# A change to a kernel

A Trainium2 kernel in raw Bass. Each change is traced through the code before it is run; then its result is given, and at the end why.

## The inputs

From the reference program:

~~~python
D_MODEL = 1024
BATCH = 1
SEQ = 256
DEPTH = 1
GDN_HEADS = 8
GDN_DK = 128
GDN_DV = 128
GDN_CONV = 4
GDN_CHUNK = 64
NSA_HEADS = 8
NSA_GROUPS = 2
NSA_DH = 128
CMP_BLOCK = 32
CMP_STRIDE = 16
CMP_HIDDEN = 256
SEL_BLOCK = 64
SEL_TOPN = 16
WINDOW = 512
NSA_Q_BLOCK = 32
FORCE_BONUS = 1000.0
REL_BUCKETS = 32
REL_MAX_DIST = 1024
FFN_HIDDEN = ((8 * D_MODEL + 3 * 256 - 1) // (3 * 256)) * 256
NORM_EPS = 1e-6
GDN_QK_W = GDN_HEADS * GDN_DK
GDN_V_W = GDN_HEADS * GDN_DV
NSA_W = NSA_HEADS * NSA_DH
NSA_KV_W = NSA_GROUPS * NSA_DH
IN_SPLITS = (GDN_QK_W, GDN_QK_W, GDN_V_W, GDN_V_W, GDN_HEADS, GDN_HEADS,
             NSA_W, 6 * NSA_KV_W, 3 * NSA_HEADS, 2 * D_MODEL)
IN_WIDTH = sum(IN_SPLITS)
kernel_name = "hybrid_gdn_nsa_gated_merge_swiglu"
_drawn_inputs = setup_inputs
def setup_inputs(seed: int = 0) -> dict:
    key = jax.random.key(seed)
    ks = jax.random.split(key, 21)
    L = DEPTH
    f32 = jnp.float32
    def nrm(k, shape, scale):
        return jax.random.normal(k, shape, f32) * scale
    dt = jnp.exp(jax.random.uniform(ks[5], (L, GDN_HEADS), f32, math.log(1e-3), math.log(1e-1)))
    return {
        "x": nrm(ks[0], (BATCH, SEQ, D_MODEL), 1.0),
        "norm1_w": 1.0 + nrm(ks[1], (L, D_MODEL), 0.02),
        "w_in": nrm(ks[2], (L, D_MODEL, IN_WIDTH), D_MODEL ** -0.5),
        "conv_w": nrm(ks[3], (L, GDN_CONV, 2 * GDN_QK_W + GDN_V_W), GDN_CONV ** -0.5),
        "a_log": jnp.log(jax.random.uniform(ks[4], (L, GDN_HEADS), f32, 1.0, 16.0)),
        "dt_bias": dt + jnp.log(-jnp.expm1(-dt)),
        "gdn_norm_w": 1.0 + nrm(ks[6], (L, GDN_DV), 0.02),
        "cmp_pe": nrm(ks[7], (L, 2, CMP_BLOCK, NSA_DH), 0.02),
        "cmp_w1": nrm(ks[8], (L, 2, CMP_BLOCK * NSA_DH, CMP_HIDDEN), (CMP_BLOCK * NSA_DH) ** -0.5),
        "cmp_w2": nrm(ks[9], (L, 2, CMP_HIDDEN, NSA_DH), CMP_HIDDEN ** -0.5),
        "q_norm_w": 1.0 + nrm(ks[10], (L, NSA_DH), 0.02),
        "k_norm_w": 1.0 + nrm(ks[11], (L, 3, NSA_DH), 0.02),
        "rel_bias": nrm(ks[12], (REL_BUCKETS, NSA_HEADS), 0.5),
        "w_proj_a": nrm(ks[13], (L, GDN_V_W, D_MODEL), GDN_V_W ** -0.5),
        "w_proj_b": nrm(ks[14], (L, NSA_W, D_MODEL), NSA_W ** -0.5),
        "w_out": nrm(ks[15], (L, D_MODEL, D_MODEL), D_MODEL ** -0.5),
        "norm2_w": 1.0 + nrm(ks[16], (L, D_MODEL), 0.02),
        "w_gate": nrm(ks[17], (L, D_MODEL, FFN_HIDDEN), D_MODEL ** -0.5),
        "w_up": nrm(ks[18], (L, D_MODEL, FFN_HIDDEN), D_MODEL ** -0.5),
        "w_down": nrm(ks[19], (L, FFN_HIDDEN, D_MODEL), FFN_HIDDEN ** -0.5),
    }
def setup_inputs(seed=0):
    import zlib
    import numpy as np
    out = dict(_drawn_inputs(seed))
    spreads = {}
    factors = {'norm1_w': 4.28,
     'gdn_norm_w': 8.0,
     'cmp_pe': 43.521,
     'q_norm_w': 8.0,
     'k_norm_w': 8.0,
     'norm2_w': 13.517,
     'rel_bias': 4.98}
    for name, (base, spread) in spreads.items():
        noise = np.random.default_rng([zlib.crc32(name.encode()), seed]).standard_normal(out[name].shape)
        drawn = base * np.exp(spread * noise) if base else spread * noise
        out[name] = jnp.asarray(drawn.astype(out[name].dtype))
    for name, factor in factors.items():
        out[name] = (out[name] * factor).astype(out[name].dtype)
    return out
~~~

## The kernel

This version passes the check below. Parts that the changes do not touch are left out, as marked.

~~~python
import math
from contextlib import ExitStack
import concourse.bass as bass
import numpy as np
from concourse import mybir
D_MODEL, SEQ = 1024, 256
HEADS, DH = 8, 128
GROUPS = 2
CMP_BLOCK, CMP_STRIDE, CMP_HIDDEN = 32, 16, 256
NCMP = SEQ // CMP_STRIDE - CMP_BLOCK // CMP_STRIDE + 1
CONV = 4
REL_BUCKETS, REL_MAX_DIST = 32, 1024
FFN = ((8 * D_MODEL + 3 * 256 - 1) // (3 * 256)) * 256
EPS = 1e-6
P = 128
TT = SEQ // P
KT = D_MODEL // P
CW = 256
LEVELS = int(math.log2(P))
NEG = -1e30
GQ, GK, GV, GZ = (i * D_MODEL for i in range(4))
GA = 4 * D_MODEL
NQ = GA + 2 * HEADS
NKV = NQ + D_MODEL
KV_W = GROUPS * DH
NGATE = NKV + 6 * KV_W
MGATE = NGATE + 3 * HEADS
NSMALL = 2 * HEADS + 3 * HEADS
ROW_N1, ROW_N2, ROW_GDN, ROW_QN, ROW_KN, ROW_PE = 0, KT, 2 * KT, 2 * KT + 1, 2 * KT + 2, 2 * KT + 5
NROWS = ROW_PE + 2 * CMP_BLOCK
def weight_chunks():
    out = [("gk", i) for i in range(4)] + [("gq", i) for i in range(4)] + [("gv", i) for i in range(4)]
    out += [("kc", 0), ("vc", 0)] + [("cmpk", i) for i in range(4)] + [("nq", i) for i in range(4)]
    out += [("ks", 0)] + [("cmpv", i) for i in range(4)] + [("vs", 0), ("kw", 0), ("vw", 0)] + [("gz", i) for i in range(4)]
    out += [("mga", 0), ("mga", 1), ("pa", 0), ("mga", 2), ("pa", 1), ("mga", 3), ("pa", 2), ("pa", 3)]
    for i in range(4):
        out += [("mgb", i), ("pb", i)]
    out += [("wo", i) for i in range(4)]
    nf = FFN // P
    for j in range(nf // 2):
        out += [("gu", 2 * j), ("gu", 2 * j + 1)]
        if j >= 1:
            out += [("dn", j - 1)]
    out += [("dn", nf // 2 - 1)]
    return out
CHUNKS = weight_chunks()
AT = {k: n for n, k in enumerate(CHUNKS)}
TOKEN_MAJOR = ("ks", "vs", "kw", "vw", "wo")
NO_BANK = ("cmpk", "cmpv", "dn")
COPIED = ("gk", "gq", "gv", "nq", "ks", "vs", "kw", "vw", "kc", "vc")
UNSPLIT = ("cmpk", "cmpv")
BANK_USE, COPY_NO = {}, {}
for _n, (_k, _i) in enumerate(CHUNKS):
    if _k not in NO_BANK:
        BANK_USE[_n] = len(BANK_USE)
    if _k in COPIED:
        COPY_NO[_n] = len(COPY_NO)
BANK_USER = {u: n for n, u in BANK_USE.items()}
SPLIT = [n for n, (k, _) in enumerate(CHUNKS) if k not in UNSPLIT]
SPLIT_NO = {n: s for s, n in enumerate(SPLIT)}
LAST_OF_KIND = (("pb", 3), ("wo", 3))
SUB = 16
NSUB = P // SUB
FIRST_LEVEL = int(math.log2(SUB))
STAGES = ["row", "kt", "vt", "knT", "gram", "kq", "m1t", "at"]
BEFORE_SOLVE, SOLVE_AFTER, SOLVE_GAP = len(STAGES), 5, 13
# ... lines 67 to 69 left out
NB = 4
GRING = 3
def stage_use(name, b):
    return NB * STAGES.index(name) + b
FIRST_STAGE_SLOT = AT["gv", 3] + 1
UNITS = [(h, t) for h in range(HEADS) for t in range(TT)]
FIRST_UNIT_SLOT = AT["gz", 1]
def slot_stages(n, half):
    if (n, half) == (AT["mga", 0], 1):
        return ["ot"]
    i = 2 * (n - FIRST_STAGE_SLOT) + half
    if BEFORE_SOLVE <= i < BEFORE_SOLVE + SOLVE_GAP:
        return []
    i -= SOLVE_GAP if i >= BEFORE_SOLVE else 0
    return [STAGES[i]] if 0 <= i < len(STAGES) - 1 else []
def slot_solves(n, half):
    return 2 * (n - FIRST_STAGE_SLOT) + half == BEFORE_SOLVE + SOLVE_AFTER
W2_K, TURN_KC, LOGITS_C, TURN_PC, W2_V, TURN_KS, TURN_KW = 0, 1, 2, 3, 7, 8, 9
MISC_SLOTS = {W2_K: (AT["nq", 1], 0), TURN_KC: (AT["nq", 2], 0), LOGITS_C: (AT["cmpv", 1], 1),
# ... lines 89 to 91 left out
def slot_misc(n, half):
    return [m for m, where in MISC_SLOTS.items() if where == (n, half)]
def slot_units(n, half):
    i = 2 * (n - FIRST_UNIT_SLOT) + half
    return [i] if 0 <= i < len(UNITS) + 3 else []
def hybrid_block(nc, x, norm1_w, w_in, conv_w, a_log, dt_bias, gdn_norm_w, cmp_pe, cmp_w1, cmp_w2,
# ... lines 98 to 100 left out
    ALU, ACT, AX = mybir.AluOpType, mybir.ActivationFunctionType, mybir.AxisListType
    ctx = ExitStack()
    with ctx:
        KB = 1024
        base = 16512
        cursor = [base]
        def at(name, addr, shape, dt=f32):
            return nc.alloc_sbuf_tensor_at(name, shape, dt, offset=addr)
        def take(nbytes):
            a = cursor[0]
            cursor[0] += (nbytes + 31) // 32 * 32
            return a
        def own(name, shape, dt=f32):
            n = int(np.prod(shape[1:])) * (1 if dt == u8 else 4)
            return at(name, take(n), shape, dt)
        NRAW, NSPL = 3, 2
        raw = [own(f"raw{i}", [P, KT, CW]) for i in range(NRAW)]
        w_hi = [own(f"w_hi{i}", [P, KT, CW], f32r) for i in range(NSPL)]
        w_lo = [own(f"w_lo{i}", [P, KT, CW], f32r) for i in range(NSPL)]
        h_hi, h_lo = own("h_hi", [P, KT, SEQ], f32r), own("h_lo", [P, KT, SEQ], f32r)
        yb_at = take(16 * KB)
        yb_hi, yb_lo = at("yb_hi", yb_at, [P, KT, SEQ], f32r), at("yb_lo", yb_at + 8 * KB, [P, KT, SEQ], f32r)
        cmp_raw = at("cmp_raw", yb_at, [P, 2, GROUPS, SEQ])
        flat = at("flat", yb_at + 4 * KB, [P, CMP_BLOCK, 32])
        sel4 = at("sel4", yb_at + 8 * KB, [P, 32])
        key_tok = at("key_tok", yb_at + 12 * KB, [P, 2, 4, DH])
        pcT = at("pcT", yb_at, [NCMP, 16, P])
        arena = take(72 * KB)
        def ar(i, name, shape=(P, 16, P), dt=f32, off=0):
            return at(name, arena + i * 8 * KB + off, list(shape), dt)
        kT, qT, vT, kn, ET, AXb, ATb, Db, DTb = (ar(i, n) for i, n in enumerate(
            ["kT", "qT", "vT", "kn", "ET", "AXb", "ATb", "Db", "DTb"]))
        x_sb = ar(0, "x_sb", (P, TT, D_MODEL))
        xn_sb = ar(1, "xn_sb", (P, TT, D_MODEL))
        cin = [ar(5, f"cin{i}", (P, 2, SEQ + 8), off=i * 2112) for i in range(2)]
        cacc = [ar(6, f"cacc{i}", (P, 2, SEQ), off=i * 2 * KB) for i in range(2)]
        cth = [ar(6, f"cth{i}", (P, 2, SEQ), off=(2 + i) * 2 * KB) for i in range(2)]
        csq = [ar(7, f"csq{i}", (P, 2, SEQ), off=i * 2 * KB) for i in range(2)]
        ya_hi, ya_lo = ar(5, "ya_hi", (P, KT, SEQ), f32r), ar(6, "ya_lo", (P, KT, SEQ), f32r)
        mix = ar(7, "mix", (P, KT, SEQ))
        mix_hi, mix_lo = ar(3, "mix_hi", (P, KT, SEQ), f32r), ar(4, "mix_lo", (P, KT, SEQ), f32r)
        x1 = ar(0, "x1", (P, TT, D_MODEL))
        x1n = ar(1, "x1n", (P, TT, D_MODEL))
        sg = [ar(2, f"sg{i}", (P, SEQ), off=i * KB) for i in range(2)]
        gu = [ar(2, f"gu{i}", (P, SEQ), off=(2 + i) * KB) for i in range(2)]
        g_hi = [ar(8, f"g_hi{i}", (P, SEQ), f32r, off=i * KB) for i in range(4)]
        g_lo = [ar(8, f"g_lo{i}", (P, SEQ), f32r, off=(4 + i) * KB) for i in range(4)]
        out_sb = ar(1, "out_sb", (P, TT, D_MODEL))
        pmix = ar(8, "pmix", (P, 2, SEQ))
        z_at = cursor[0]
        zsT = own("zsT", [P, HEADS, SEQ])
        cmp2 = at("cmp2", z_at, [P, 2, 2, DH])
        kc = at("kc", z_at + 2 * KB, [NCMP, GROUPS, DH])
        pc = at("pc", z_at + 3 * KB, [P, HEADS, TT, NCMP])
        pcm = at("pcm", z_at + 4 * KB, [P, HEADS, TT])
        pcs = at("pcs", z_at + 4 * KB + 64, [P, HEADS, TT])
        sub_m = at("sub_m", z_at + 5 * KB, [P, SUB * SUB])
        sub_t = at("sub_t", z_at + 6 * KB, [P, SUB * SUB])
        sub_tt = at("sub_tt", z_at + 7 * KB, [P, SUB * SUB])
        nqT = own("nqT", [P, HEADS, SEQ])
        bias_up = at("bias_up", cursor[0] - 8 * KB, [P, HEADS, SEQ])
        bias_g = own("bias_g", [P, HEADS, SEQ])
        ksT, kwT = own("ksT", [P, GROUPS, SEQ]), own("kwT", [P, GROUPS, SEQ])
# ... lines 164 to 205 left out
        ps = [ctx.enter_context(nc.psum_tensor(f"ps{i}", [P, 512], f32)) for i in range(8)]
# ... lines 207 to 209 left out
        def sem(name):
            return ctx.enter_context(nc.semaphore(name))
        raw_in = [sem(f"raw_in{i}") for i in range(NRAW)]
        hi_done, lo_done = sem("hi_done"), sem("lo_done")
        half_done = sem("half_done")
# ... lines 215 to 223 left out
        tr_ready, h_hi_done, h_lo_done = sem("tr_ready"), sem("h_hi_done"), sem("h_lo_done")
# ... lines 225 to 229 left out
        et_ready, kf_ready, ss_ready, on_ready = (sem(n) for n in (
            "et_ready", "kf_ready", "ss_ready", "on_ready"))
        sub_out, sub_in, solved, sub_back, diag_in = (sem(n) for n in (
            "sub_out", "sub_in", "solved", "sub_back", "diag_in"))
        small_raw, small_mm = sem("small_raw"), sem("small_mm")
        o_ready, of_ready, zt, zs_done = sem("o_ready"), sem("of_ready"), sem("zt"), sem("zs_done")
        nq_sq = sem("nq_sq")
        key_in, key_n = sem("key_in"), sem("key_n")
        flat_done = sem("flat_done")
        m_pe, m_out = sem("m_pe"), sem("m_out")
        hid_raw, hid_mm, hid_th, hid_done, pc_s, pc_e = (sem(n) for n in ("hid_raw", "hid_mm", "hid_th", "hid_done", "pc_s", "pc_e"))
        l_mm, s_done, e_done, p_done, t_mm, t_out, v_mm, v_out = (sem(n) for n in (
            "l_mm", "s_done", "e_done", "p_done", "t_mm", "t_out", "v_mm", "v_out"))
        ya_hi_done, ya_lo_done, yb_hi_done, yb_lo_done = (sem(n) for n in ("ya_hi_done", "ya_lo_done", "yb_hi_done", "yb_lo_done"))
        mg_done, pa_done, pb_read, mix_done, mix_hi_done, mix_lo_done = (sem(n) for n in (
            "mg_done", "pa_done", "pb_read", "mix_done", "mix_hi_done", "mix_lo_done"))
        x1_done, sg_done, gu_done, g_hi_done, g_lo_done, fin = (sem(n) for n in (
            "x1_done", "sg_done", "gu_done", "g_hi_done", "g_lo_done", "fin"))
        def wait_bank(eng, n):
            if n not in BANK_USE or BANK_USE[n] < 2:
                return
            m = BANK_USER[BANK_USE[n] - 2]
            kind, i = CHUNKS[m]
            if kind in COPIED:
                eng.wait_ge(copied, COPY_NO[m] + 1)
            elif kind in ("mga", "mgb"):
                eng.wait_ge(mg_done, i + 1 + (4 if kind == "mgb" else 0))
            else:
                eng.wait_ge({"gz": zs_done, "pa": pa_done, "pb": pb_read, "wo": x1_done, "gu": gu_done}[kind], i + 1)
        def chunk_source(n):
            kind, i = CHUNKS[n]
            wide = lambda w, c: w.rearrange("(k p) n -> p k n", p=P)[:, :, c:c + CW]
            first = {"gk": GK, "gq": GQ, "gv": GV, "gz": GZ, "nq": NQ, "kc": NKV, "vc": NKV + KV_W, "ks": NKV + 2 * KV_W,
                     "vs": NKV + 3 * KV_W, "kw": NKV + 4 * KV_W, "vw": NKV + 5 * KV_W, "mga": MGATE, "mgb": MGATE + D_MODEL}
            if kind in first:
                return [(slice(0, CW), wide(w_in[0], first[kind] + i * CW))]
            if kind in ("pa", "pb", "wo"):
                return [(slice(0, CW), wide({"pa": w_proj_a, "pb": w_proj_b, "wo": w_out}[kind][0], i * CW))]
            if kind in ("cmpk", "cmpv"):
                w = cmp_w1[0, 0 if kind == "cmpk" else 1].rearrange("(j p) n -> p j n", p=P)
                return [(slice(0, CW), w[:, i * KT:(i + 1) * KT, :])]
            if kind == "gu":
                return [(slice(0, P), w_gate[0].rearrange("(k p) n -> p k n", p=P)[:, :, i * P:(i + 1) * P]),
                        (slice(P, CW), w_up[0].rearrange("(k p) n -> p k n", p=P)[:, :, i * P:(i + 1) * P])]
            return [(None, w_down[0].rearrange("(k p) n -> p k n", p=P)[:, 2 * i:2 * i + 2, :])]
        def tap(k, a, j):
            tile_no = {0: 8, 1: 0, 2: 16}[k // 4] + 2 * (k % 4) + a
            return cols_a[:, j * 24 + tile_no:j * 24 + tile_no + 1]
        def loads_before(n):
            return sum(len(chunk_source(m)) for m in range(n % NRAW, n + 1, NRAW))
        def wait_use(eng, name, b):
            u = stage_use(name, b)
            eng.wait_ge(g_out[u % GRING], u // GRING + 1)
        def level_columns(name):
            return {f"X{LEVELS - 1}": slice(0, P // 2), f"Z{LEVELS - 1}": slice(P // 2, P)}.get(name, slice(0, P))
        def problems(t, b):
            return t[:, 4 * b:4 * b + 4, :]
        def pcol(name, b):
            return col[name][:, 2 * b:2 * b + 2, :].rearrange("p h t -> p (h t)")
        def wide_col(name, b):
            return pcol(name, b).unsqueeze(2).to_broadcast([P, 4, P])
        block = ctx.enter_context(nc.Block())
        @block.sync
        def _(sp):
            sp.dma_start(x_sb[:], x[0].rearrange("(t p) d -> p t d", p=P)).then_inc(x_in, 16)
            sp.dma_start(ident[:], c_ident).then_inc(ident_in, 16)
            def load_chunk(n):
                if n >= NRAW:
                    m = n - NRAW
                    if m in SPLIT_NO:
                        sp.wait_ge(hi_done, SPLIT_NO[m] + 1)
                        sp.wait_ge(lo_done, SPLIT_NO[m] + 1)
                    else:
                        sp.wait_ge(half_done, 2 * m + 2)
                for where, src in chunk_source(n):
                    r = raw[n % NRAW]
                    dst = r[:, :, where] if where is not None else r[:].rearrange("p k c -> p (k c)").rearrange("p (k c) -> p k c", k=2)
                    sp.dma_start(dst, src).then_inc(raw_in[n % NRAW], 16)
# ... lines 308 to 311 left out
            for i in range(4):
                sp.wait_ge(fin, i + 1)
                t, c = i // 2, i % 2
                sp.dma_start(out[0].rearrange("(t p) d -> p t d", p=P)[:, t, c * 512:(c + 1) * 512],
# ... lines 316 to 364 left out
        def _(act):
            count = [0]
            def link(ins):
                count[0] += 1
                ins.then_inc(act_step, 1)
                act.wait_ge(act_step, count[0])
            act.dma_start(rows_a[:], conv_w[0].rearrange("j (c p) -> (j c) p", p=P)).then_inc(vec_in, 16)
            act.dma_start(rows_b[ROW_N1:ROW_N1 + KT, :], norm1_w[0].rearrange("(k p) -> k p", p=P)).then_inc(vec_in, 16)
            act.dma_start(rows_b[ROW_N2:ROW_N2 + KT, :], norm2_w[0].rearrange("(k p) -> k p", p=P)).then_inc(vec_in, 16)
            act.dma_start(rows_b[ROW_GDN:ROW_GDN + 1, :], gdn_norm_w).then_inc(vec_in, 16)
            act.dma_start(rows_b[ROW_QN:ROW_QN + 1, :], q_norm_w).then_inc(vec_in, 16)
# ... lines 376 to 382 left out
            def split_hi(n):
                if n not in SPLIT_NO:
                    return
                s = SPLIT_NO[n]
                act.wait_ge(raw_in[n % NRAW], 16 * loads_before(n))
                if s >= NSPL:
                    act.wait_ge(half_done, 2 * SPLIT[s - NSPL] + 2)
                nc.scalar.activation(w_hi[s % NSPL][:], raw[n % NRAW][:], ACT.Copy).then_inc(hi_done, 1)
            act.wait_ge(x_in, 16)
            for t in range(TT):
                nc.scalar.activation(xn_sb[:, t, :], x_sb[:, t, :], ACT.Square, accum_out=scol["x"][:, t:t + 1]).then_inc(xss, 1)
            split_hi(0)
            act.wait_ge(small_in, 32)
            nc.scalar.activation(wsm_hi[:], wsm[:], ACT.Copy).then_inc(pre_act, 1)
            for k in range(KT):
                act.wait_ge(tr_ready, k // 2 + 1)
                if k == 0:
                    act.wait_ge(pre_dve, 2)
                nc.scalar.activation(h_hi[:, k, :], ps[2 + k // 2][:, (k % 2) * SEQ:(k % 2 + 1) * SEQ], ACT.Copy,
                                     scale=cols_b[:, ROW_N1 + k:ROW_N1 + k + 1]).then_inc(h_hi_done, 1)
            act.wait_ge(pre_pe, 4)
            nc.scalar.activation(small_ch[:], ps[1][0:NSMALL, 0:SEQ], ACT.Copy).then_inc(small_raw, 1)
            def small_gates():
                act.wait_ge(cols_ready, 1)
                link(nc.scalar.activation(col["t0"][:], col["t0"][:], ACT.Exp))
                link(nc.scalar.activation(col["t0"][:], col["t0"][:], ACT.Ln, bias=ones[:, 0:1]))
                act.wait_ge(misc_in, 96)
                nc.scalar.activation(par[:, 0, :], par[:, 0, :], ACT.Exp)
                nc.scalar.activation(col["beta"][:], small[:, :, HEADS:2 * HEADS].rearrange("p t h -> p h t"), ACT.Tanh, scale=0.5)
                nc.scalar.activation(gates[:], small[:, :, 2 * HEADS:], ACT.Tanh, scale=0.5).then_inc(pre_act, 1)
            def decay_factors():
                act.wait_ge(cols_ready, 2)
                nc.scalar.activation(col["eg"][:], col["gc"][:], ACT.Exp)
                nc.scalar.activation(col["kf"][:], col["gl"][:], ACT.Exp).then_inc(pre_act, 1)
            def evacuate(n):
                kind, i = CHUNKS[n]
                if n not in BANK_USE:
                    return
                u = BANK_USE[n]
                bank = stream_ps[u % 2][:].rearrange("p (a c) -> p a c", a=2)
                act.wait_ge(half_done, 2 * n + 2)
                if kind in ("gk", "gq", "gv"):
                    k = {"gk": 0, "gq": 4, "gv": 8}[kind] + i
                    if k >= 2:
                        act.wait_ge(conv_done, k - 1)
                    else:
                        act.wait_ge(pre_dve, 1)
                    nc.scalar.activation(cin[k % 2][:, :, CONV - 1:CONV - 1 + SEQ], bank, ACT.Copy)
                    for a in range(2):
                        ins = nc.scalar.activation(cacc[k % 2][:, a, :], bank[:, a, :], ACT.Copy, scale=tap(k, a, CONV - 1))
                    ins.then_inc(copied, 1)
                elif kind == "gz":
                    if i == 0:
                        act.wait_ge(colsum, 12)
                    else:
                        act.wait_ge(zs_done, i)
                    nc.scalar.activation(gate_t[:], bank, ACT.Tanh, scale=0.5).then_inc(zt, 1)
                elif kind == "nq":
                    nc.scalar.activation(nqT[:, 2 * i:2 * i + 2, :], bank, ACT.Copy).then_inc(copied, 1)
                    act.wait_ge(copied, COPY_NO[n] + 1)
                    if i >= 1:
                        act.wait_ge(colsum, 8 + i)
                    nc.scalar.activation(nsq[:], nqT[:, 2 * i:2 * i + 2, :], ACT.Square).then_inc(nq_sq, 1)
                elif kind in ("ks", "kw"):
                    j = 0 if kind == "ks" else 1
                    nc.scalar.activation(key_tok[:, j, :, :].rearrange("p a d -> p (a d)"), stream_ps[u % 2][:], ACT.Copy).then_inc(copied, 1)
                    act.wait_ge(copied, COPY_NO[n] + 1)
                    for q in range(4):
                        nc.scalar.activation(sc[j][:].rearrange("p a c -> p (a c)")[:, q * DH:(q + 1) * DH], key_tok[:, j, q, :], ACT.Square,
                                             accum_out=ksum[:, 4 * j + q:4 * j + q + 1]).then_inc(key_in, 1)
                elif kind in ("vs", "vw"):
                    dst = vs if kind == "vs" else vw
                    nc.scalar.activation(dst[:].rearrange("p t g d -> p (t g d)"), stream_ps[u % 2][:], ACT.Copy).then_inc(copied, 1)
                elif kind in ("kc", "vc"):
                    j = 0 if kind == "kc" else 1
                    nc.scalar.activation(cmp_raw[:, j, :, :], bank, ACT.Copy).then_inc(copied, 1)
                elif kind in ("mga", "mgb"):
                    j = i + (4 if kind == "mgb" else 0)
                    if kind == "mga" and i != 1:
                        act.wait_ge(pa_done if i else zs_done, i - 1 if i else 4)
                    elif kind == "mgb":
                        act.wait_ge(pb_read if i >= 2 else pa_done, i - 1 if i >= 2 else 3 + i)
                    nc.scalar.activation(gates_t[i % 2][:], bank, ACT.Tanh, scale=0.5).then_inc(mg_done, 1)
                elif kind == "gu":
                    if i >= 2:
                        act.wait_ge(gu_done, i - 1)
                    nc.scalar.activation(sg[i % 2][:], bank[:, 0, :], ACT.Silu).then_inc(sg_done, 1)
            def evacuate_late(n):
                kind, i = CHUNKS[n]
                if kind == "wo":
                    act.wait_ge(x1_done, i + 1)
                    for t in range(TT):
                        c = slice(i * CW, (i + 1) * CW)
                        nc.scalar.activation(x1n[:, t, c], x1[:, t, c], ACT.Square, accum_out=xs[:, t, i:i + 1]).then_inc(xss, 1)
                elif kind == "pb":
                    act.wait_ge(mix_done, i + 1)
                    nc.scalar.activation(mix_hi[:, 2 * i:2 * i + 2, :], mix[:, 2 * i:2 * i + 2, :], ACT.Copy, scale=0.5).then_inc(mix_hi_done, 1)
                elif kind == "gu":
                    act.wait_ge(gu_done, i + 1)
                    if i >= 4:
                        act.wait_ge(half_done, 2 * AT["dn", (i - 4) // 2] + 1 + i % 2)
                    nc.scalar.activation(g_hi[i % 4][:], gu[i % 2][:], ACT.Copy).then_inc(g_hi_done, 1)
            def conv_step(k, part):
                if part == 0:
                    act.wait_ge(conv_acc, k + 1)
                    nc.scalar.activation(cth[k % 2][:], cacc[k % 2][:], ACT.Tanh, scale=0.5).then_inc(conv_th, 1)
                elif k < 8:
                    act.wait_ge(conv_done, k + 1)
                    if k >= 2:
                        act.wait_ge(colsum, k - 1)
                    src = (kT if k < 4 else qT)[:, 4 * (2 * (k % 4)) // 2:4 * (2 * (k % 4)) // 2 + 4, :]
                    nc.scalar.activation(csq[k % 2][:].rearrange("p a (t c) -> p (a t) c", t=TT), src, ACT.Square).then_inc(conv_sq, 1)
            def gdn(name):
                for b in range(NB):
# ... lines 497 to 502 left out
                    elif name in ("knT", "at") or name[0] in "XT":
                        dst = {"k": kT, "a": ATb, "X": AXb, "T": DTb}[name[0]]
                        act.wait_ge(g_mm, u + 1)
                        c = level_columns(name)
                        nc.scalar.activation(problems(dst, b)[:, :, c], b4[:, :, c], ACT.Copy).then_inc(done, 1)
                    elif name == "w0":
                        act.wait_ge(g_mm, u + 1)
                        link(nc.scalar.activation(problems(AXb, b)[:, 0:4:2, :], b4[:, 0:2, :], ACT.Copy))
                        nc.scalar.activation(problems(Db, b)[:, 1:4:2, :], b4[:, 2:4, :], ACT.Copy, scale=-1.0).then_inc(done, 1)
                    elif name == "v1":
                        act.wait_ge(g_mm, u + 1)
# ... lines 514 to 527 left out
            def misc(m):
# ... lines 529 to 534 left out
                elif m == TURN_KC:
                    act.wait_ge(m_pe, m + 1)
                    nc.scalar.activation(kcT[:, :, 0:NCMP], log_ps[:, 0:32].rearrange("p (g c) -> p g c", g=GROUPS)[:, :, 0:NCMP],
                                         ACT.Copy, scale=wk[:, 0:1]).then_inc(m_out, 1)
                elif m == W2_V:
                    act.wait_ge(m_pe, m + 1)
                    nc.scalar.activation(vc[:].rearrange("p g d -> p (g d)"), log_ps[0:NCMP, 0:GROUPS * DH], ACT.Copy).then_inc(m_out, 1)
                elif m == LOGITS_C:
                    act.wait_ge(pc_s, 1)
                    nc.scalar.activation(pc[:], pc[:], ACT.Exp).then_inc(pc_e, 1)
                elif m >= TURN_PC:
                    act.wait_ge(m_pe, m + 1)
                    q = 4 * (m - TURN_PC)
                    nc.scalar.activation(pcT[:, q:q + 4, :], log_ps[0:NCMP, :].rearrange("p (a c) -> p a c", a=4), ACT.Copy).then_inc(m_out, 1)
            def hidden(c):
                act.wait_ge(hid_mm, c + 1)
                nc.scalar.activation(hid[:, c, :, :].rearrange("p a m -> p (a m)"), ps[7][:, 0:64], ACT.Tanh, scale=0.5).then_inc(hid_th, 1)
            def unit(i):
# ... lines 553 to 560 left out
                if 2 <= i < len(UNITS) + 2:
# ... lines 562 to 566 left out
                    nb = 2 * (t + 1)
                    nc.scalar.activation(pt[j % 2][:, 0:nb, :], pt_ps[:].rearrange("p (a c) -> p a c", a=4)[:, 0:nb, :], ACT.Copy).then_inc(t_out, 1)
                if i >= 3:
                    j = i - 3
                    h, t = UNITS[j]
                    act.wait_ge(v_mm, j + 1)
                    nc.scalar.activation(nqT[:, h, t * P:(t + 1) * P], pv_ps[:, 0:P], ACT.Copy).then_inc(v_out, 1)
            def second_norm():
                for k in range(KT):
                    act.wait_ge(tr_ready, 4 + k // 2 + 1)
                    nc.scalar.activation(h_hi[:, k, :], ps[2 + k // 2][:, (k % 2) * SEQ:(k % 2 + 1) * SEQ], ACT.Copy,
                                         scale=cols_b[:, ROW_N2 + k:ROW_N2 + k + 1]).then_inc(h_hi_done, 1)
            for n in range(len(CHUNKS) + 1):
                kind, i = CHUNKS[n] if n < len(CHUNKS) else (None, 0)
# ... lines 581 to 602 left out
                if n == AT["mga", 1]:
                    act.wait_ge(zs_done, 4 + NB)
                    for b in range(NB):
                        nc.scalar.activation(ya_hi[:, 2 * b:2 * b + 2, :], zsT[:, 2 * b:2 * b + 2, :], ACT.Copy).then_inc(ya_hi_done, 1)
                for half in range(2):
                    for name in slot_stages(n, half):
                        gdn(name)
                    if n - 1 in (AT["cmpk", 3], AT["cmpv", 3]):
                        c = 0 if n - 1 == AT["cmpk", 3] else 1
                        if half == 0:
                            act.wait_ge(half_done, 2 * n)
                            nc.scalar.activation(hid_tok[:], ps[6][:, 0:CW], ACT.Copy).then_inc(hid_raw, 1)
                        else:
                            hidden(c)
# ... lines 617 to 623 left out
                if n == AT["mgb", 0]:
                    act.wait_ge(v_out, len(UNITS))
                    for b in range(NB):
                        nc.scalar.activation(yb_hi[:, 2 * b:2 * b + 2, :], nqT[:, 2 * b:2 * b + 2, :], ACT.Copy).then_inc(yb_hi_done, 1)
        @block.vector
        def _(dve):
            count = [0]
            def link(ins):
                count[0] += 1
                ins.then_inc(dve_step, 1)
                dve.wait_ge(dve_step, count[0])
            def split_lo(n):
                if n not in SPLIT_NO:
                    return
                s = SPLIT_NO[n]
                dve.wait_ge(raw_in[n % NRAW], 16 * loads_before(n))
                dve.wait_ge(hi_done, s + 1)
                nc.vector.tensor_tensor(w_lo[s % NSPL][:], raw[n % NRAW][:], w_hi[s % NSPL][:].bitcast(f32),
                                        ALU.subtract).then_inc(lo_done, 1)
            def rsqrt(y, xx, u, done=None):
                link(nc.vector.tensor_scalar(u.bitcast(i32), xx.bitcast(i32), 1, None, ALU.logical_shift_right))
                link(nc.vector.tensor_scalar(y.bitcast(i32), u.bitcast(i32), -1, 0x5F3759DF, ALU.mult, ALU.add))
                for k in range(3):
                    link(nc.vector.tensor_tensor(u, y, y, ALU.mult))
                    link(nc.vector.scalar_tensor_tensor(u, u, -0.5, xx, ALU.mult, ALU.mult))
                    last = nc.vector.scalar_tensor_tensor(y, u, 1.5, y, ALU.add, ALU.mult)
                    if done is None or k < 2:
                        link(last)
                    else:
                        last.then_inc(done, 1)
            def normalise(src, dst, norms_before):
                dve.wait_ge(xss, norms_before + TT)
                link(nc.vector.tensor_scalar(scol["x"][:, 2:4], scol["x"][:, 0:2], 1.0 / D_MODEL, EPS, ALU.mult, ALU.add))
                rsqrt(scol["x"][:, 4:6], scol["x"][:, 2:4], scol["x"][:, 6:8])
                for t in range(TT):
                    nc.vector.tensor_scalar(dst[:, t, :], src[:, t, :], scol["x"][:, 4 + t:5 + t], None, ALU.mult).then_inc(xn_done, 1)
            def h_low(before, row):
                for k in range(KT):
                    dve.wait_ge(h_hi_done, before + 2 * (k // 2) + 2)
                    nc.vector.scalar_tensor_tensor(h_lo[:, k, :], ps[2 + k // 2][:, (k % 2) * SEQ:(k % 2 + 1) * SEQ],
                                                   cols_b[:, row + k:row + k + 1], h_hi[:, k, :].bitcast(f32),
                                                   ALU.mult, ALU.subtract).then_inc(h_lo_done, 1)
            nc.vector.memset(cin[0][:, :, 0:3], 0.0)
            nc.vector.memset(cin[1][:, :, 0:3], 0.0).then_inc(pre_dve, 1)
# ... lines 668 to 696 left out
            def decay_factors():
                dve.wait_ge(pre_pe, 5)
                link(nc.vector.tensor_copy(col["gc"][:].rearrange("p h t -> p (h t)"), ps[7][:, 384:400]))
                nc.vector.tensor_tensor(col["gl"][:].rearrange("p h t -> p (h t)"), ps[7][:, 400:416],
                                        col["gc"][:].rearrange("p h t -> p (h t)"), ALU.subtract).then_inc(cols_ready, 1)
                dve.wait_ge(pre_act, 3)
                link(nc.vector.tensor_tensor(col["kf"][:, :, 1], col["beta"][:, :, 1], col["eg"][:, :, 1], ALU.mult))
# ... lines 704 to 718 left out
            def conv_finish(k):
                dve.wait_ge(conv_th, k + 1)
                dst = (kT, qT, vT)[k // 4][:, 4 * (k % 4):4 * (k % 4) + 4, :]
                v = lambda t: t[:].rearrange("p a (t c) -> p (a t) c", t=TT)
                nc.vector.scalar_tensor_tensor(dst, v(cth[k % 2]), 1.0, v(cacc[k % 2]), ALU.add, ALU.mult).then_inc(conv_done, 1)
            def inverse_norm(name, bank, scale, eps, after):
                f = lambda n: col[n][:].rearrange("p h t -> p (h t)")
                link(nc.vector.tensor_scalar(f("t1"), bank[:, 0:16], scale, eps, ALU.mult, ALU.add))
                rsqrt(f(name), f("t1"), f("t2"))
                return nc.vector.tensor_scalar(f(name), f(name), after, None, ALU.mult)
            def gdn(name):
                for b in range(NB):
# ... lines 731 to 774 left out
                    elif name == "ot":
                        dve.wait_ge(zs_done, 4)
                        z = zsT[:, 2 * b:2 * b + 2, :].rearrange("p h (t c) -> p (h t) c", t=TT)
                        nc.vector.scalar_tensor_tensor(z, b4, zw[:], z, ALU.mult, ALU.mult).then_inc(zs_done, 1)
            def solve_diagonal():
                view = lambda t, o, *dims: bass.AP(t[:].tensor, o, [[t.shape[1], P]] + [list(d) for d in dims])
# ... lines 781 to 809 left out
            def keys(j):
                dve.wait_ge(key_in, 4 * j + 4)
                link(nc.vector.tensor_scalar(kr[:, 4 * j:4 * j + 4], ksum[:, 4 * j:4 * j + 4], 1.0 / DH, EPS, ALU.mult, ALU.add))
                rsqrt(scol["c"][:, 4 * j:4 * j + 4], kr[:, 4 * j:4 * j + 4], scol["d"][:, 0:4])
                nc.vector.tensor_tensor(key_tok[:, j, :, :], key_tok[:, j, :, :],
                                        scol["c"][:, 4 * j:4 * j + 4].unsqueeze(2).to_broadcast([P, 4, DH]), ALU.mult).then_inc(key_n, 1)
            def flatten(c):
                dve.wait_ge(copied, COPY_NO[AT["kc" if c == 0 else "vc", 0]] + 1)
                if c == 1:
                    dve.wait_ge(half_done, 2 * AT["cmpk", 3] + 2)
                else:
                    link(nc.vector.tensor_reduce(sel4[:], ident[:].rearrange("p (a m) -> p m a", m=32), AX.X, ALU.add))
# ... lines 822 to 829 left out
            def hidden(c):
                dve.wait_ge(hid_th, c + 1)
                f = hid[:, c, :, :].rearrange("p a m -> p (a m)")
                link(nc.vector.scalar_tensor_tensor(f, f, 1.0, ps[7][:, 0:64], ALU.add, ALU.mult))
                nc.vector.tensor_scalar(hid[:, c, :, :], hid[:, c, :, :], 0.5, None, ALU.mult).then_inc(hid_done, 1)
# ... lines 835 to 878 left out
                    j = i - 1
                    h, t = UNITS[j]
                    w = P * (t + 1)
                    dve.wait_ge(e_done, 2 * j + 2)
                    c2 = slice(2 * (j % 3), 2 * (j % 3) + 2)
                    link(nc.vector.reciprocal(scol["fac"][:, c2], scol["se"][:, c2]))
                    link(nc.vector.tensor_tensor(scol["fac"][:, c2], scol["fac"][:, c2], gates[:, t, 3 * h + 1:3 * h + 3], ALU.mult))
                    for a in range(2):
                        nc.vector.tensor_scalar(sc[j % 3][:, a, 0:w], sc[j % 3][:, a, 0:w], scol["fac"][:, 2 * (j % 3) + a:2 * (j % 3) + a + 1],
                                                None, ALU.mult).then_inc(p_done, 1)
            def evacuate(n):
                kind, i = CHUNKS[n]
                if n not in BANK_USE:
                    return
                u = BANK_USE[n]
                bank = stream_ps[u % 2][:].rearrange("p (a c) -> p a c", a=2)
                if kind == "gz":
                    dve.wait_ge(zt, i + 1)
                    nc.vector.scalar_tensor_tensor(zsT[:, 2 * i:2 * i + 2, :], gate_t[:], 1.0, bank, ALU.add, ALU.mult).then_inc(zs_done, 1)
                elif kind == "pa":
                    dve.wait_ge(mg_done, i + 1)
                    dve.wait_ge(half_done, 2 * n + 2)
                    nc.vector.scalar_tensor_tensor(mix[:, 2 * i:2 * i + 2, :], gates_t[i % 2][:], 1.0, bank, ALU.add, ALU.mult).then_inc(pa_done, 1)
                elif kind == "pb":
                    dve.wait_ge(mg_done, 4 + i + 1)
                    dve.wait_ge(half_done, 2 * n + 2)
                    nc.vector.scalar_tensor_tensor(pmix[:], gates_t[i % 2][:], 1.0, bank, ALU.add, ALU.mult).then_inc(pb_read, 1)
                elif kind == "wo":
                    dve.wait_ge(half_done, 2 * n + 2)
                    dve.wait_ge(xres_in, 16)
                    nc.vector.tensor_tensor(x1[:, :, i * CW:(i + 1) * CW], x1[:, :, i * CW:(i + 1) * CW], bank, ALU.add).then_inc(x1_done, 1)
                elif kind == "gu":
                    dve.wait_ge(sg_done, i + 1)
                    if i >= 2:
                        dve.wait_ge(g_hi_done, i - 1)
                    nc.vector.tensor_tensor(gu[i % 2][:], sg[i % 2][:], bank[:, 1, :], ALU.mult).then_inc(gu_done, 1)
            def evacuate_late(n):
                kind, i = CHUNKS[n]
                if kind == "pb":
                    dve.wait_ge(pb_read, i + 1)
                    nc.vector.tensor_tensor(mix[:, 2 * i:2 * i + 2, :], mix[:, 2 * i:2 * i + 2, :], pmix[:], ALU.add).then_inc(mix_done, 1)
                    dve.wait_ge(mix_hi_done, i + 1)
                    nc.vector.scalar_tensor_tensor(mix_lo[:, 2 * i:2 * i + 2, :], mix[:, 2 * i:2 * i + 2, :], 0.5,
                                                   mix_hi[:, 2 * i:2 * i + 2, :].bitcast(f32), ALU.mult, ALU.subtract).then_inc(mix_lo_done, 1)
                elif kind == "gu":
                    dve.wait_ge(g_hi_done, i + 1)
                    nc.vector.tensor_tensor(g_lo[i % 4][:], gu[i % 2][:], g_hi[i % 4][:].bitcast(f32), ALU.subtract).then_inc(g_lo_done, 1)
            for n in range(len(CHUNKS) + 1):
                kind, _ = CHUNKS[n] if n < len(CHUNKS) else (None, 0)
                if n == 0:
                    split_lo(1)
# ... lines 930 to 997 left out
            for i in range(4):
                dve.wait_ge(half_done, 2 * len(CHUNKS))
                t, c = i // 2, i % 2
                nc.vector.tensor_tensor(out_sb[:, t, c * 512:(c + 1) * 512], x1[:, t, c * 512:(c + 1) * 512], ps[4 + i][:], ALU.add).then_inc(fin, 1)
        @block.tensor
        def _(pe):
            def three(pairs, bank, lhs, rhs, start, stop):
                (lh, ll), (rh, rl) = pairs
                pe.matmul(bank, lhs(lh), rhs(rh), start=start, stop=False)
                pe.matmul(bank, lhs(lh), rhs(rl), start=False, stop=False)
                return pe.matmul(bank, lhs(ll), rhs(rh), start=False, stop=stop)
            def transpose(o, i, n=P):
                return pe.transpose(o, i, ident[0:n, 0:n])
            def to_channels(src, before):
                pe.wait_ge(xn_done, before)
                for k in range(KT):
                    for t in range(TT):
                        o = (k % 2) * SEQ + t * P
                        last = transpose(ps[2 + k // 2][:, o:o + P], src[:, t, k * P:(k + 1) * P])
                    if k % 2:
                        last.then_inc(tr_ready, 1)
# ... lines 1019 to 1027 left out
            for k in range(KT):
                pe.wait_ge(h_hi_done, k + 1)
                pe.wait_ge(h_lo_done, k + 1)
                last = three(((wsm_hi, wsm_lo), (h_hi, h_lo)), ps[1][0:NSMALL, 0:SEQ],
                             lambda a: a[:, k, :], lambda a: a[:, k, :], k == 0, k == KT - 1)
            last.then_inc(pre_pe, 1)
            def decay_columns():
                pe.wait_ge(const_in, 32)
                pe.wait_ge(pre_dve, 5)
                pe.wait_ge(ones_set, 2)
                for t in range(TT):
                    pe.matmul(ps[7][:, 384 + t:400:2], upper[:], col["g"][:, :, t], start=True, stop=True)
                    last = pe.matmul(ps[7][:, 400 + t:416:2], ones_sq[:], col["g"][:, :, t], start=True, stop=True)
                last.then_inc(pre_pe, 1)
            def half_chunk(n, half):
# ... lines 1043 to 1061 left out
                if kind in ("cmpk", "cmpv"):
                    c = 0 if kind == "cmpk" else 1
                    if i == 0 and half == 0:
# ... lines 1065 to 1067 left out
                        else:
                            pe.wait_ge(rq_ready, 1)
                    for j in range(half * KT // 2, (half + 1) * KT // 2):
                        g = 32 * (j % 4)
                        last = pe.matmul(ps[6][g:g + 32, 0:CW], flat[:, i * KT + j, :], raw[n % NRAW][:, j, :],
                                         start=(i == 0 and j < 4), stop=(i == 3 and j >= 4))
                elif kind == "dn":
                    h2, l2 = (w[:].rearrange("p k c -> p (k c)").rearrange("p (k c) -> p k c", k=2) for w in (hi, lo))
                    tile_no = 2 * i + half
                    pe.wait_ge(g_hi_done, tile_no + 1)
                    pe.wait_ge(g_lo_done, tile_no + 1)
                    gh, gl = g_hi[tile_no % 4], g_lo[tile_no % 4]
                    for t in range(TT):
                        for c in range(2):
                            last = three(((gh, gl), (h2, l2)), ps[4 + 2 * t + c][:],
                                         lambda a: a[:, t * P:(t + 1) * P], lambda a: a[:, half, c * 512:(c + 1) * 512],
                                         tile_no == 0, tile_no == FFN // P - 1)
                else:
                    bank = stream_ps[BANK_USE[n] % 2][:, half * SEQ:(half + 1) * SEQ]
                    for k in range(KT):
                        if n == AT["gu", 0] and half == 0:
                            pe.wait_ge(h_hi_done, KT + k + 1)
                            pe.wait_ge(h_lo_done, KT + k + 1)
                        if split and i == 0 and half == 0 and k % 2 == 0:
                            for parts in split:
                                pe.wait_ge(parts, k // 2 + 1)
                        if kind in TOKEN_MAJOR:
                            last = three((acts, (hi, lo)), bank, lambda a: a[:, k, half * P:(half + 1) * P], lambda a: a[:, k, :],
                                         k == 0, k == KT - 1)
                        else:
                            last = three(((hi, lo), acts), bank, lambda a: a[:, k, half * P:(half + 1) * P], lambda a: a[:, k, :],
                                         k == 0, k == KT - 1)
                return last
            def column_sums(sq, bank, first, is_ready, value):
                pe.wait_ge(is_ready, value)
                for a in range(2):
                    for t in range(TT):
                        last = pe.matmul(bank[:, first + 2 * a + t:first + 2 * a + t + 1], sq[:, a, t * P:(t + 1) * P], ones[:, 0:1],
                                         start=True, stop=True)
                last.then_inc(colsum, 1)
            def gdn(name):
                for b in range(NB):
                    u = stage_use(name, b)
                    if name == "ot" and b == GRING:
                        pe.wait_ge(zs_done, 4 + 1)
                    elif u >= GRING:
                        pe.wait_ge(g_out[u % GRING], u // GRING)
# ... lines 1115 to 1256 left out
            for n in range(len(CHUNKS)):
                kind, _ = CHUNKS[n]
                for half in range(2):
                    last = half_chunk(n, half)
                    last.then_inc(half_done, 1)
                    if n == 0 and half == 0:
                        pe.wait_ge(small_raw, 1)
# ... lines 1264 to 1319 left out
INS = ["x", "norm1_w", "w_in", "conv_w", "a_log", "dt_bias", "gdn_norm_w", "cmp_pe", "cmp_w1", "cmp_w2", "q_norm_w", "k_norm_w",
       "rel_bias", "w_proj_a", "w_proj_b", "w_out", "norm2_w", "w_gate", "w_up", "w_down"]
def kernel(**inputs):
# ... lines 1323 to 1327 left out
    args = [nc.dram_tensor("in_" + n, a.shape, mybir.dt.from_np(a.dtype), kind="ExternalInput").ap() for n, a in arrays.items()]
    scratch = nc.dram_tensor("bias_rows", [HEADS, 384], mybir.dt.float32, kind="Internal").ap()
    subs = [nc.dram_tensor(n, [P, SUB * SUB], mybir.dt.float32, kind="Internal").ap() for n in ("sub_a", "sub_d", "sub_dt")]
    out = nc.dram_tensor("out_0", [1, SEQ, D_MODEL], mybir.dt.float32, kind="ExternalOutput").ap()
# ... lines 1332 to 1335 left out
~~~

## The check

Each version is built for the chip and then run in the instruction-level simulator with its race detector on. The run must end, and the outputs must be finite and agree with the reference within bounds. A version can fail by a data race, a semaphore race, a deadlock, NaN or inf, wrong values, a read of memory that it has not written, or a refusal by the build. The simulator fills memory that was never written with NaN and refuses most reads of bytes that still belong to an earlier tile.

## Change 1, to the kernel above

~~~diff
--- before.py
+++ after.py
@@ -46,7 +46,7 @@
 CHUNKS = weight_chunks()
 AT = {k: n for n, k in enumerate(CHUNKS)}
 TOKEN_MAJOR = ("ks", "vs", "kw", "vw", "wo")
-NO_BANK = ("cmpk", "cmpv", "dn")
+NO_BANK = ("cmpk", "cmpv", "dn", "gu")
 COPIED = ("gk", "gq", "gv", "nq", "ks", "vs", "kw", "vw", "kc", "vc")
 UNSPLIT = ("cmpk", "cmpv")
 BANK_USE, COPY_NO = {}, {}
@@ -117,7 +117,9 @@
         raw = [own(f"raw{i}", [P, KT, CW]) for i in range(NRAW)]
         w_hi = [own(f"w_hi{i}", [P, KT, CW], f32r) for i in range(NSPL)]
         w_lo = [own(f"w_lo{i}", [P, KT, CW], f32r) for i in range(NSPL)]
+        h_at = cursor[0]
         h_hi, h_lo = own("h_hi", [P, KT, SEQ], f32r), own("h_lo", [P, KT, SEQ], f32r)
+        h_both = at("h_both", h_at, [P, 2, KT, SEQ], f32r)
         yb_at = take(16 * KB)
         yb_hi, yb_lo = at("yb_hi", yb_at, [P, KT, SEQ], f32r), at("yb_lo", yb_at + 8 * KB, [P, KT, SEQ], f32r)
         cmp_raw = at("cmp_raw", yb_at, [P, 2, GROUPS, SEQ])
@@ -143,6 +145,8 @@
         x1n = ar(1, "x1n", (P, TT, D_MODEL))
         sg = [ar(2, f"sg{i}", (P, SEQ), off=i * KB) for i in range(2)]
         gu = [ar(2, f"gu{i}", (P, SEQ), off=(2 + i) * KB) for i in range(2)]
+        gsum = [ar(2, f"gsum{i}", (P, SEQ), off=(4 + i) * KB) for i in range(2)]
+        usum = [ar(2, f"usum{i}", (P, SEQ), off=(6 + i) * KB) for i in range(2)]
         g_hi = [ar(8, f"g_hi{i}", (P, SEQ), f32r, off=i * KB) for i in range(4)]
         g_lo = [ar(8, f"g_lo{i}", (P, SEQ), f32r, off=(4 + i) * KB) for i in range(4)]
         out_sb = ar(1, "out_sb", (P, TT, D_MODEL))
@@ -243,9 +247,16 @@
         ya_hi_done, ya_lo_done, yb_hi_done, yb_lo_done = (sem(n) for n in ("ya_hi_done", "ya_lo_done", "yb_hi_done", "yb_lo_done"))
         mg_done, pa_done, pb_read, mix_done, mix_hi_done, mix_lo_done = (sem(n) for n in (
             "mg_done", "pa_done", "pb_read", "mix_done", "mix_hi_done", "mix_lo_done"))
-        x1_done, sg_done, gu_done, g_hi_done, g_lo_done, fin = (sem(n) for n in (
-            "x1_done", "sg_done", "gu_done", "g_hi_done", "g_lo_done", "fin"))
+        gside, uside = sem("gside"), sem("uside")
+        x1_done, gsum_done, usum_done, sg_done, gu_done, g_hi_done, g_lo_done, fin = (sem(n) for n in (
+            "x1_done", "gsum_done", "usum_done", "sg_done", "gu_done", "g_hi_done", "g_lo_done", "fin"))
         def wait_bank(eng, n):
+            kind, i = CHUNKS[n]
+            if kind == "gu":
+                if i == 0:
+                    eng.wait_ge(x1_done, 4)
+                elif i >= 2:
+                    eng.wait_ge(usum_done, i - 1)
             if n not in BANK_USE or BANK_USE[n] < 2:
                 return
             m = BANK_USER[BANK_USE[n] - 2]
@@ -255,7 +266,7 @@
             elif kind in ("mga", "mgb"):
                 eng.wait_ge(mg_done, i + 1 + (4 if kind == "mgb" else 0))
             else:
-                eng.wait_ge({"gz": zs_done, "pa": pa_done, "pb": pb_read, "wo": x1_done, "gu": gu_done}[kind], i + 1)
+                eng.wait_ge({"gz": zs_done, "pa": pa_done, "pb": pb_read, "wo": x1_done}[kind], i + 1)
         def chunk_source(n):
             kind, i = CHUNKS[n]
             wide = lambda w, c: w.rearrange("(k p) n -> p k n", p=P)[:, :, c:c + CW]
@@ -416,6 +427,14 @@
                 nc.scalar.activation(col["kf"][:], col["gl"][:], ACT.Exp).then_inc(pre_act, 1)
             def evacuate(n):
                 kind, i = CHUNKS[n]
+                if kind == "gu":
+                    for half, (part, copied_one) in enumerate(((gsum, gside), (usum, uside))):
+                        act.wait_ge(half_done, 2 * n + 1 + half)
+                        if i >= 2:
+                            act.wait_ge(gu_done, i - 1)
+                        nc.scalar.activation(part[i % 2][:], ps[2 * (i % 2) + half][:, SEQ:], ACT.Copy).then_inc(copied_one, 1)
+                    act.wait_ge(gsum_done, i + 1)
+                    nc.scalar.activation(sg[i % 2][:], gsum[i % 2][:], ACT.Silu).then_inc(sg_done, 1)
                 if n not in BANK_USE:
                     return
                 u = BANK_USE[n]
@@ -463,10 +482,6 @@
                     elif kind == "mgb":
                         act.wait_ge(pb_read if i >= 2 else pa_done, i - 1 if i >= 2 else 3 + i)
                     nc.scalar.activation(gates_t[i % 2][:], bank, ACT.Tanh, scale=0.5).then_inc(mg_done, 1)
-                elif kind == "gu":
-                    if i >= 2:
-                        act.wait_ge(gu_done, i - 1)
-                    nc.scalar.activation(sg[i % 2][:], bank[:, 0, :], ACT.Silu).then_inc(sg_done, 1)
             def evacuate_late(n):
                 kind, i = CHUNKS[n]
                 if kind == "wo":
@@ -888,6 +903,16 @@
                                                 None, ALU.mult).then_inc(p_done, 1)
             def evacuate(n):
                 kind, i = CHUNKS[n]
+                if kind == "gu":
+                    dve.wait_ge(gside, i + 1)
+                    nc.vector.tensor_tensor(gsum[i % 2][:], gsum[i % 2][:], ps[2 * (i % 2)][:, 0:SEQ], ALU.add).then_inc(gsum_done, 1)
+                    dve.wait_ge(uside, i + 1)
+                    nc.vector.tensor_tensor(usum[i % 2][:], usum[i % 2][:], ps[2 * (i % 2) + 1][:, 0:SEQ], ALU.add).then_inc(usum_done, 1)
+                    dve.wait_ge(usum_done, i + 1)
+                    dve.wait_ge(sg_done, i + 1)
+                    if i >= 2:
+                        dve.wait_ge(g_hi_done, i - 1)
+                    nc.vector.tensor_tensor(gu[i % 2][:], sg[i % 2][:], usum[i % 2][:], ALU.mult).then_inc(gu_done, 1)
                 if n not in BANK_USE:
                     return
                 u = BANK_USE[n]
@@ -907,11 +932,6 @@
                     dve.wait_ge(half_done, 2 * n + 2)
                     dve.wait_ge(xres_in, 16)
                     nc.vector.tensor_tensor(x1[:, :, i * CW:(i + 1) * CW], x1[:, :, i * CW:(i + 1) * CW], bank, ALU.add).then_inc(x1_done, 1)
-                elif kind == "gu":
-                    dve.wait_ge(sg_done, i + 1)
-                    if i >= 2:
-                        dve.wait_ge(g_hi_done, i - 1)
-                    nc.vector.tensor_tensor(gu[i % 2][:], sg[i % 2][:], bank[:, 1, :], ALU.mult).then_inc(gu_done, 1)
             def evacuate_late(n):
                 kind, i = CHUNKS[n]
                 if kind == "pb":
@@ -1082,12 +1102,21 @@
                             last = three(((gh, gl), (h2, l2)), ps[4 + 2 * t + c][:],
                                          lambda a: a[:, t * P:(t + 1) * P], lambda a: a[:, half, c * 512:(c + 1) * 512],
                                          tile_no == 0, tile_no == FFN // P - 1)
+                elif kind == "gu":
+                    bank = ps[2 * (i % 2) + half]
+                    for k in range(KT):
+                        if i == 0 and half == 0:
+                            pe.wait_ge(h_hi_done, KT + k + 1)
+                            pe.wait_ge(h_lo_done, KT + k + 1)
+                        cross = lambda stop: pe.matmul(bank[:], hi[:, k, half * P:(half + 1) * P], h_both[:, :, k, :], start=(k == 0), stop=stop)
+                        if k == 0:
+                            cross(False)
+                        last = pe.matmul(bank[:, 0:SEQ], lo[:, k, half * P:(half + 1) * P], h_hi[:, k, :], start=False, stop=False)
+                        if k > 0:
+                            last = cross(k == KT - 1)
                 else:
                     bank = stream_ps[BANK_USE[n] % 2][:, half * SEQ:(half + 1) * SEQ]
                     for k in range(KT):
-                        if n == AT["gu", 0] and half == 0:
-                            pe.wait_ge(h_hi_done, KT + k + 1)
-                            pe.wait_ge(h_lo_done, KT + k + 1)
                         if split and i == 0 and half == 0 and k % 2 == 0:
                             for parts in split:
                                 pe.wait_ge(parts, k // 2 + 1)
~~~

### Trace

1. The hunks in order:
 - `NO_BANK` gains "gu", so gu chunks leave `BANK_USE`.
 - `h_both` is laid at `h_at` over `h_hi` and `h_lo`.
 - `gsum` and `usum` take bytes 4 to 8 KiB of arena slot 2.
 - Semaphores `gside`, `uside`, `gsum_done` and `usum_done` are added.
 - `wait_bank` gets a gu branch and loses "gu" from its table.
 - ScalarE evacuation of gu becomes two copies of columns 256:512 and a Silu.
 - VectorE evacuation becomes two adds from columns 0:256 and a product.
 - TensorE gu chunks use banks `ps[2 * (i % 2) + half]`, with a 512-wide cross matmul. The h waits move into this branch.

2. Bookkeeping: `BANK_USE` counts chunks outside `NO_BANK`. The gu chunks come after every other bank user (only dn is interleaved), so no earlier number moves. Both `evacuate` functions run the gu work before `if n not in BANK_USE: return`, so nothing falls through to `BANK_USE[n]`. In TensorE the gu branch precedes the `else` that indexes `BANK_USE[n]`. FFN is 8959 // 768 = 11, times 256, so 2816: 22 tiles, gu 0 to 21.

3. The alias: `h_hi` is 8*256*4 = 8192 bytes, a multiple of 32, so `h_lo` starts at `h_at + 8192`. In `h_both` [P, 2, KT, SEQ], index 0 of the second dim covers `h_hi` and index 1 covers `h_lo`. The slice `h_both[:, :, k, :]` is h_hi[k] then h_lo[k], 512 elements, dim 0 alone stepping partitions. Writers are the second-norm ScalarE copies and VectorE `h_low`, both stored as f32r. In gu 0, half 0, trip k, `h_hi_done >= 8+k+1` and `h_lo_done >= 8+k+1` precede the read of both parts. By k=7 both are at 16, and TensorE carries that into later chunks. `hi` and `lo` are defined in left-out lines of `half_chunk`, but the old branch indexed them the same way.

4. Does accumulation lose anything? At k=0 the cross matmul goes first with start=True over all 512 columns, which is the whole 2 KiB bank. Then `lo*h_hi` adds into 0:256, its bits set by the cross. At k=3, lo then cross, both without start. At k=7, lo, then the cross with stop=True over all columns, and `last` is that cross. Columns 0:256 hold hi*h_hi + lo*h_hi, and 256:512 hold hi*h_lo. Their sum is the former three products. The lambda reads `k` when called within its own trip, so start is right. The Trainium skill puts the limit at one bank and 512 columns, which this meets exactly. The destination is written [P, 512] and the moving operand [P, 2, 256]: equal counts of 512 columns in the same order.

5. Bank owners: gu 0 writes ps0 and ps1, gu 1 ps2 and ps3, gu 2 ps0 and ps1 again. The dn accumulators are ps4 to ps7, disjoint. `stream_ps` is in left-out lines; the early use of `ps[1]` and its `small_raw` wait fit ps0 and ps1. For gu 0, `x1_done >= 4` covers all wo reads by VectorE. Banks ps2 and ps3 were last read by second-norm evacuation, whose `h_hi_done` and `h_lo_done` reach 16 within gu 0. So gu 1 needs no wait, even with its branch in `wait_bank` empty.

6. Can gu 2 overwrite unread data? It waits `usum_done >= 1`. VectorE's usum 0 follows its gsum 0 on a strict FIFO, and each add came after ScalarE's copy through `gside` and `uside`. So all four reads of ps0 and ps1 are behind that increment. For gu 21 the value is 20, meaning tile 19, same parity. The call site of `wait_bank` lies in left-out half_chunk lines; it served gu before.

7. Bank collisions, which the Trainium skill counts even for two readers: ScalarE reads ps0 columns 256:512 after `half_done >= 2n+1`, while TensorE writes ps1. VectorE reads ps0 only after `gside >= i+1`, which fires when that copy ends. Meanwhile ScalarE reads ps1, and VectorE reaches ps1 after `uside >= i+1`. No pair shares a bank at once.

8. SBUF reuse: ScalarE writes gsum[0] for i=2 after `gu_done >= 1`. That product needed `sg_done >= 1`, hence the Silu read of gsum 0 is finished, and it read usum 0 itself. The same wait guards sg. VectorE adds in place after `gside`, and the Silu waits `gsum_done >= i+1`. Before the product, VectorE waits `usum_done >= i+1`, closing the same-engine read-after-write. The old `g_hi_done >= i-1` guard on gu[i%2] is kept. For bytes 4 to 8 KiB of slot 2, the printed former occupant is vT, whose use ends long before. sg, gu, gsum and usum occupy 0-2, 2-4, 4-6 and 6-8 KiB, with no overlap.

9. Operands: each VectorE add has one PSUM input and one SBUF input, fp32 out to SBUF. The ScalarE copies read PSUM columns and write fp32 SBUF. The new tensors are aliases in existing storage, so no space grows.

10. New cycle? ScalarE now waits inside `evacuate` for VectorE's gsum of the same tile. VectorE's add needs only `gside`, already issued. The hazard would be VectorE blocked earlier in its queue on something ScalarE issues later: `split_lo` on `hi_done`, or `evacuate_late` on `g_hi_done`. The slot ordering is in left-out loop lines. The printed code already has ScalarE waiting for same-chunk VectorE work in `evacuate_late` for wo (`x1_done >= i+1`), but there it is late. If both engines run split, evacuate, late alike, for i=2: copies, adds, Silu, product, g_hi, g_lo, with no cycle. TensorE's gu i+2 waits on tile i only, the same distance as before. The left-out order leaves a remainder here.

11. Semaphores: `gside` and `uside` are raised by ScalarE alone, `gsum_done` and `usum_done` by VectorE alone, each one per tile in order. Totals are 22 and waits reach 22. Removed waits: the gu_done bank guard is replaced by `usum_done`, and the h waits are carried over.

12. Weighing: no printed line shows a fault. The riskiest new access is gu i+2's start matmul over banks read by two engines, closed by `eng.wait_ge(usum_done, i - 1)`. The remaining doubts are a wait cycle through the unseen slot order and the 3-D moving operand. The forecast is a pass.

Verdict before the run: it passes the check (chance of passing: 80 in 100).

### Result

The version read memory that it had not written, or went out of bounds.

~~~text
RuntimeError: Attempt to read data for sbuf tensor h_both_58 (id: 15) accessed memory that's potentially conflicting with
  - h_hi_56 (line 108, 
~~~

## Trying a fix

The message, cut after `line 108, `, refuses a read through `h_both_58` of bytes that conflict with `h_hi_56`; line 108 is given for `h_hi_56`. The second norm writes `h_hi` by ScalarE and `h_lo` by VectorE, under those tensors. No instruction writes `h_both`, yet the new `cross` in the gu branch reads `h_both[:, :, k, :]`. The addresses agree, `h_lo` lying 8192 bytes after `h_hi`, but the bytes still belong to `h_hi`. `h_both = at("h_both", h_at, ...)` set it off. The repair must put writer and reader under one tensor. Making `h_hi` and `h_lo` slices of `h_both` does so and keeps the 512-column matmul. Among the printed overlays added by the change, `gsum` and `usum` are written before they are read, so they need no such repair.

~~~diff
--- before.py
+++ after.py
@@ -118,7 +118,6 @@
         w_hi = [own(f"w_hi{i}", [P, KT, CW], f32r) for i in range(NSPL)]
         w_lo = [own(f"w_lo{i}", [P, KT, CW], f32r) for i in range(NSPL)]
-        h_at = cursor[0]
-        h_hi, h_lo = own("h_hi", [P, KT, SEQ], f32r), own("h_lo", [P, KT, SEQ], f32r)
-        h_both = at("h_both", h_at, [P, 2, KT, SEQ], f32r)
+        h_both = own("h_both", [P, 2, KT, SEQ], f32r)
+        h_hi, h_lo = h_both[:, 0, :, :], h_both[:, 1, :, :]
         yb_at = take(16 * KB)
         yb_hi, yb_lo = at("yb_hi", yb_at, [P, KT, SEQ], f32r), at("yb_lo", yb_at + 8 * KB, [P, KT, SEQ], f32r)
~~~

Every printed write and read of the two parts now names one tensor, so the cross matmul reads bytes that its own tensor holds. The space stays 16384 bytes at the same address, and `h_hi[:, k, :]` and its bitcast also work on a slice. Left-out uses that need a tensor rather than a slice could break. The first fault may also have hidden a wait cycle in the unseen slot order, through `gsum_done`. Both risks look small, so a pass is likelier. Chance of passing: 80 in 100.

The patched version passed the check.

The run confirms that both halves may be read through slices of one allocation, that no left-out use of `h_hi` or `h_lo` broke, and that no wait cycle through `gsum_done` showed. Addresses, instructions and waits are as before, so the patch quiets the check without changing what the program does; it was not run on a chip. It adds no order and gives up no part of the change.

## Why change 1 failed

The deciding rule comes from the check's statement, as the failed run bears out: most reads are refused while their bytes belong to another tensor, whatever the addresses and waits. Before the change the gu matmuls read each half under the name that wrote it. By the code, a chip would find the right bytes at those addresses, since `h_hi_done` and `h_lo_done` order them; no chip run shows this.

The trace in hindsight. Step 3 went wrong. It found the aliasing and asked only about addresses and time: "Writers are the second-norm ScalarE copies and VectorE `h_low`", both ordered before the read. It assumed that bytes written under `h_hi` and `h_lo` may be read under `h_both`, although the check says that the simulator "refuses most reads of bytes that still belong to an earlier tile". Step 9 repeated the miss: it called the new tensors "aliases in existing storage" and looked only at space.

The other overlays in the printed code, such as `yb_hi` over `cmp_raw` or `bias_up` over `nqT`, do not license this one. For such an overlay the trace has to show that a write under the reading name comes first, and the diff holds no write to `h_both`.

Step 12 named the gu bank reuse as the riskiest access and left the alias out of its remaining doubts. Its "no printed line shows a fault" was false: the `h_both = at(...)` line and the cross matmul that reads `h_both` are both printed. The two doubts that it did name, the wait cycle and the 3-D moving operand, did not come true: the patched version keeps both the waits and the operand, and it passed.

To carry over. When a change lays a second tensor over live ones with `alloc_sbuf_tensor_at`, check for each read that its bytes were last written under the tensor it reads through; correct addresses and waits do not satisfy this simulator. Views sliced from one allocation passed here where separate overlapping allocations were refused.
